# A change to a kernel

A Trainium2 kernel in raw Bass. Each change is traced through the code before it is run; then its result is given, and at the end why.

## The inputs

From the reference program:

~~~python
D_MODEL = 1024
BATCH = 1
SEQ = 512
DEPTH = 2
N_MIXERS = 4
F32 = jnp.float32
ROPE_THETA = 10000.0
DEEPNORM_ALPHA = (2.0 * DEPTH) ** 0.25
DEEPNORM_BETA = (8.0 * DEPTH) ** -0.25
LN_EPS = 1e-5
NEG_INF = -1e30
D_FF = ((8 * D_MODEL + 3 * 256 - 1) // (3 * 256)) * 256
RWKV_HEAD_DIM = 64
RWKV_HEADS = D_MODEL // RWKV_HEAD_DIM
RWKV_LORA_DECAY = 64
RWKV_LORA_ICLR = 64
RWKV_LORA_GATE = 128
RWKV_GN_EPS = 64e-5
GDN_HEAD_DIM = 128
GDN_HEADS = D_MODEL // GDN_HEAD_DIM
GDN_CONV = 4
GDN_CHUNK = 64
GDN_QKV = 3 * GDN_HEADS * GDN_HEAD_DIM
GDN_PROJ = 4 * GDN_HEADS * GDN_HEAD_DIM + 2 * GDN_HEADS
DIFF_HEADS = 8
DIFF_HEAD_DIM = D_MODEL // (2 * DIFF_HEADS)
ATTN_Q_BLOCK = 128
SWA_HEAD_DIM = 64
SWA_Q_HEADS = D_MODEL // SWA_HEAD_DIM
SWA_KV_HEADS = SWA_Q_HEADS // 8
SWA_WINDOW = 128
SWA_QKV = (SWA_Q_HEADS + 2 * SWA_KV_HEADS) * SWA_HEAD_DIM
D_MIX = D_MODEL
MLA_HEADS = 4
MLA_NOPE = 128
MLA_ROPE = 64
MLA_V = 128
Q_LORA = 384
KV_LORA = 256
ROPE_BASE = 10000.0
def setup_inputs(seed=0):
    out = dict(first_inputs(seed))
    for name, value in second_inputs(seed + 1).items():
        if name != "x":
            out[name + "_2"] = value
    return out
def setup_inputs(seed=0):
    import zlib
    import numpy as np
    out = dict(_drawn_inputs(seed))
    spreads = {}
    factors = {'rwkv_w1': 8.0,
     'rwkv_w2': 8.0,
     'rwkv_a0': 6.042,
     'rwkv_k_k': 3.654,
     'rwkv_gn_g': 8.0,
     'rwkv_gn_b': 8.0,
     'gdn_norm_g': 8.0,
     'g_qn_2': 8.0,
     'g_kvn_2': 8.0,
     's_pool_2': 8.0,
     'b_mconv_2': 8.0,
     'b_i_2': 41.834,
     'g_mh_2': 8.0,
     'b_fconv_2': 8.0}
    for name, (base, spread) in spreads.items():
        noise = np.random.default_rng([zlib.crc32(name.encode()), seed]).standard_normal(out[name].shape)
        drawn = base * np.exp(spread * noise) if base else spread * noise
        out[name] = jnp.asarray(drawn.astype(out[name].dtype))
    for name, factor in factors.items():
        out[name] = (out[name] * factor).astype(out[name].dtype)
    return out
~~~

## The kernel

This version passes the check below. Parts that the changes do not touch are left out, as marked.

~~~python
from contextlib import ExitStack
import concourse.bass as bass
import numpy as np
from concourse import mybir
F32 = mybir.dt.float32
F32R = mybir.dt.float32r
U32 = mybir.dt.uint32
ALU = mybir.AluOpType
ACT = mybir.ActivationFunctionType
AX_X = mybir.AxisListType.X
ds = bass.ds
P = 128
T = 512
D = 1024
KD = D // P
FF = 2816
KF = FF // P
C = 128
NC = T // C
# ... lines 20 to 42 left out
    spread8 = np.zeros((P, 8 * P))
# ... lines 44 to 61 left out
    at, where = 0, {}
# ... lines 63 to 67 left out
class Core:
# ... lines 69 to 73 left out
        self.const_sb = self.sb("const", [P, CONST_KEPT])
# ... lines 75 to 78 left out
        self.ps = ctx.enter_context(nc.psum_tensor("ps", [P, 8, 512], F32))
        self.col_at = {}
        self.n_cols = 0
        self.used = []
# ... lines 83 to 97 left out
        at = int(n * KD * T)
        if (at, dims) not in self.views:
# ... lines 100 to 102 left out
    def rounded_tiles(self, n, tiles=KD):
        return [self.rounded(n + k // KD, min(KD, tiles - k // KD * KD), T)[:, k % KD] for k in range(tiles)]
    def const(self, name, rows=P):
        at, n = CONST_AT[name]
        return self.const_sb[0:rows, at:at + n]
    def col(self, name, k=0, n=1):
        at = self.col_at[name] + k
        return self.cols[:, at:at + n]
    def semaphores(self, *names):
        self.count += 1
        for s in self.older:
            self.nc.release_semaphore(s)
        self.older, self.used = self.used, [self.nc.alloc_semaphore(f"{n}_{self.count}") for n in names]
        return self.used
    def clear_before(self, sp):
        for s in self.older:
            sp.sem_clear(s)
# ... lines 120 to 123 left out
            def _(sp):
                self.clear_before(sp)
CONST_KEPT = CONST_AT["cos"][0]
def turn_rows(core, loads, groups, extra_loads=(), clear=True):
    nc = core.nc
    rows = core.slot(8, len(groups), P)
    loaded, turned, copied = core.semaphores("rows_loaded", "rows_turned", "columns_copied")
    plan = []
    for g, group in enumerate(groups):
        at = 0
        first = core.n_cols
# ... lines 135 to 143 left out
        def _(sp):
            core.clear_before(sp)
            for dst, src in loads:
                sp.dma_start(dst, src).then_inc(loaded, 16)
            for g, at, n, view in plan:
                sp.dma_start(rows[at:at + n, g, :], view).then_inc(loaded, 16)
        @block.tensor
        def _(pe):
            pe.wait_ge(loaded, 16 * (len(plan) + len(loads)))
            for g, (first, n) in enumerate(groups):
                if g >= 2:
                    pe.wait_ge(copied, g - 1)
                nc.tensor.transpose(core.ps[:, g % 2, 0:n], rows[0:n, g, :],
                                    core.const("ident", n)[:, 0:n]).then_inc(turned, 1)
        @block.vector
        def _(dve):
            for g, (first, n) in enumerate(groups):
                dve.wait_ge(turned, g + 1)
                nc.vector.tensor_copy(core.cols[:, first:first + n], core.ps[:, g % 2, 0:n]).then_inc(copied, 1)
def load_x(core, x_dram):
    nc = core.nc
    rows = core.slot(0, 4, D)
    loaded, turned, copied = core.semaphores("x_loaded", "x_turned", "x_copied")
    with nc.Block() as block:
        @block.sync
        def _(sp):
            core.clear_before(sp)
            sp.dma_start(rows, x_dram.rearrange("o (a p) d -> p (o a) d", p=P)).then_inc(loaded, 16)
# ... lines 172 to 182 left out
        def _(dve):
            for k in range(KD):
                dve.wait_ge(turned, k + 1)
                nc.vector.tensor_copy(core.x[:, k], core.ps[:, k % 2]).then_inc(copied, 1)
# ... lines 187 to 198 left out
    last = nc.vector.tensor_scalar(acc, rows[:, 0], core.cond[:, 0:1], None, ALU.mult)
    for k in range(1, KD):
        dve.drain()
        last = nc.vector.scalar_tensor_tensor(acc, rows[:, k], core.cond[:, k:k + 1], acc, ALU.mult, ALU.add)
    return last
def modulation(core, layer, ada_w, blocks):
    nc = core.nc
    W = 512
    U = 2
    ring = core.slot(0, U, KD, W)
    acc = core.slot(4, U, W)
    loaded = core.semaphores("loaded_0", "loaded_1", "weighed", "summed", "cond_ready", "sums_done")
    weighed, summed, cond_ready, sums_done = loaded[2:]
# ... lines 212 to 214 left out
        def _(sp):
            core.clear_before(sp)
            for s in range(U):
                sp.dma_start(ring[:, s], view[:, :, s * W:(s + 1) * W]).then_inc(loaded[s], 16)
            with sp.Fori(1, blocks // U) as i:
                for s in range(U):
                    sp.wait_ge(weighed, (i - 1) * U + s + 1)
                    sp.dma_start(ring[:, s], view[:, :, ds(i * (U * W) + s * W, W)]).then_inc(loaded[s], 16)
        @block.scalar
        def _(act):
            nc.scalar.activation(core.cond[:], core.col("c", 0, KD), ACT.Silu).then_inc(cond_ready, 1)
# ... lines 226 to 249 left out
        self.layer, self.first, self.width, self.rounds = layer, first, width, rounds
        self.view = ada_w[layer].rearrange("(k p) n -> p k n", p=P)
        self.ring, self.acc = core.slot(ring_at, 2, KD, width), core.slot(acc_at, 2, width)
def layer_norm(core, gain, bias, summed=True):
    nc = core.nc
    z = core.x
    mean, rstd = core.stats[:, 0], core.stats[:, 1]
    square = core.slot(9, 2, T)
    (mean_summed, centred, squared, square_used, var_summed, root_ready, normed) = core.semaphores(
        "mean_summed", "centred", "squared", "square_used", "var_summed", "root_ready", "normed")
    with nc.Block() as block:
        @block.sync
        def _(sp):
            core.clear_before(sp)
# ... lines 264 to 277 left out
        def _(act):
            squares(core, act, square, centred, square_used, squared)
            act.wait_ge(var_summed, 1)
            nc.scalar.activation(rstd, rstd, ACT.Sqrt).then_inc(root_ready, 1)
            for k in range(KD):
                act.wait_ge(normed, k + 1)
                nc.scalar.activation(core.x[:, k], z[:, k], ACT.Identity, bias=core.col(bias, k), scale=core.col(gain, k))
# ... lines 285 to 298 left out
def squares(core, act, square, centred, square_used, squared, between=None):
# ... lines 300 to 306 left out
def modulate(core, layer, half, u, shifted=None):
# ... lines 308 to 312 left out
        def _(sp):
            core.clear_before(sp)
# ... lines 315 to 324 left out
def linear(core, weight, tiles, kt, rhs, ring, vector=None, scalar=None, U=2, parts=1, width=P):
# ... lines 326 to 328 left out
    loaded, done, freed = sems[:U], sems[U], sems[U + 1]
    assert tiles % U == 0
    n = tiles // U
    def drain(eng, each):
        with eng.Fori(0, n) as i:
            for s in range(U):
                eng.wait_ge(done, i * U + (U + s + 1))
                each(eng, i * U + s, [core.ps[:, s * parts + q] for q in range(parts)], s).then_inc(freed, 1)
    with nc.Block() as block:
        @block.sync
        def _(sp):
            core.clear_before(sp)
            with sp.Fori(0, n) as i:
                for s in range(U):
                    sp.wait_ge(done, i * U + (s + 1))
                    for q in range(parts):
                        sp.dma_start(ring[:, s * parts + q], weight(i * U + s, q)).then_inc(loaded[s], 16)
# ... lines 346 to 360 left out
            def _(dve):
                drain(dve, vector)
        if scalar is not None:
            @block.scalar
            def _(act):
                drain(act, scalar)
def columns(w, j, n=P):
    return w[:, ds(j * P, n)].rearrange("(k p) m -> p k m", p=P)
def products(core, tiles, kt, weight, rhs, ring_at, vector=None, scalar=None, make=None, parts=1, accumulate=False,
             U=4, extra=(), feed=None, split=True, twice=(), norm=None, square_at=None, sums=None, ride=None):
# ... lines 371 to 383 left out
    loaded = sems[:U]
# ... lines 385 to 389 left out
        mean, rstd = core.stats[:, 0], core.stats[:, 1]
# ... lines 391 to 427 left out
    with nc.Block() as block:
# ... lines 429 to 507 left out
        def _(act):
            if norm is not None:
# ... lines 510 to 516 left out
                for k in range(KD + 1):
                    if k < KD:
                        act.wait_ge(normed, k + 1)
                        nc.scalar.activation(core.x[:, k], core.x[:, k], ACT.Identity, bias=core.col(bias, k),
                                             scale=core.col(gain, k)).then_inc(scaled, 1)
# ... lines 522 to 584 left out
def residual(core, layer, half, w, rhs, ring_at, kt=KD, parts=1):
# ... lines 586 to 607 left out
def feed_forward(core, layer, norm, w_in, w_out, gate_first=True, conv=None, ride=None):
    nc = core.nc
    gq = 0 if gate_first else 1
    gate = core.stats
    h = core.slot(4.5, KF, T)
    def activate(act, j, banks, s, more):
# ... lines 614 to 616 left out
        else:
            act.wait_ge(convolved, j + 1)
            nc.scalar.activation(gate[:, s], gate[:, s], ACT.Silu,
                                 bias=core.cols[:, ds(j + conv[1], 1)]).then_inc(gated, 1)
# ... lines 621 to 634 left out
    residual(core, layer, 1, w_out, (h, core.rounded_tiles(0, KF), core.rounded_tiles(4.5, KF)), 7.25, kt=KF // 2, parts=2)
HR = 16
DECAY = float(np.exp(-0.5))
def rwkv_projections(core, A):
    nc = core.nc
    u, xx = core.slot(0, KD, T), core.slot(1, KD, T)
    mix = core.slot(2, 2, KD, T)
    rkv = core.slot(5, 3 * KD, T)
# ... lines 643 to 649 stand in the diff
        return nc.vector.scalar_tensor_tensor(mix[:, i % 2 if i > 2 else 0, k], xx[:, k], core.col("mu", i * KD + k), u[:, k],
                                              ALU.mult, ALU.add)
    loaded, mixed, summed = core.semaphores("lora_loaded", "mixed", "inner_summed")
    rank = {3: 64, 4: 64, 5: 128}
    with nc.Block() as block:
        @block.sync
        def _(sp):
            core.clear_before(sp)
            for i, name in ((3, "rwkv_w1"), (4, "rwkv_a1"), (5, "rwkv_g1")):
                sp.dma_start(down[i], A[name].rearrange("o (k p) m -> p (o k) m", p=P)).then_inc(loaded, 16)
            for i, name in ((3, "rwkv_w2"), (4, "rwkv_a2")):
                sp.dma_start(up[i], A[name].rearrange("o r n -> (o r) n")).then_inc(loaded, 16)
        @block.vector
        def _(dve):
            for i in (3, 4, 5):
                if i == 5:
                    dve.wait_ge(summed, 1)
                for k in range(KD):
                    lerp(dve, i, k).then_inc(mixed, 1)
        @block.tensor
        def _(pe):
            pe.wait_ge(loaded, 80)
            for i in (3, 4, 5):
                for k in range(KD):
                    pe.wait_ge(mixed, (i - 3) * KD + k + 1)
                    last = nc.tensor.matmul(core.ps[0:rank[i], i], down[i][:, k], mix[:, i % 2, k],
                                            start=k == 0, stop=k == KD - 1)
                last.then_inc(summed, 1)
        @block.scalar
        def _(act):
            for i, f in ((3, ACT.Tanh), (4, ACT.Identity), (5, ACT.Sigmoid)):
                act.wait_ge(summed, i - 2)
                nc.scalar.activation(inner[0:rank[i], i - 3], core.ps[0:rank[i], i], f)
    for m, name in enumerate("rkv"):
        products(core, KD, KD,
                 lambda j, q: A["rwkv_w_rkv"][0, m, :, ds(j * P, P)].rearrange("(k p) m -> p k m", p=P),
                 (mix[:, 0], core.rounded_tiles(3), core.rounded_tiles(2)), 8,
# ... lines 687 to 726 stand in the diff
    with nc.Block() as block:
        @block.sync
        def _(sp):
# ... lines 730 to 735 stand in the diff
            act.wait_ge(floored, 1)
            nc.scalar.activation(rows, rows, ACT.Sqrt).then_inc(rooted, 1)
            act.wait_ge(running, 1)
            act.wait_ge(bonus_summed, 1)
            nc.scalar.activation(t3, lw, ACT.Exp).then_inc(risen, 1)
            nc.scalar.activation(t4, lw, ACT.Exp, scale=-1.0).then_inc(fallen, 1)
            nc.scalar.activation(first[:], mid[:], ACT.Exp, scale=-1.0)
# ... lines 743 to 753 stand in the diff
                    pe.wait_ge(kk_done, i - 3)
                nc.tensor.matmul(core.ps[:, i % 4], core.const("spread16", HR)[:, i * P:(i + 1) * P], rows, start=True,
                                 stop=True).then_inc(spread, 1)
            for i in range(KD):
                pe.wait_ge(product, i + 1)
                last = nc.tensor.matmul(core.ps[0:HR, 4], core.const("heads16")[:, i * HR:(i + 1) * HR], t3[:, i],
                                        start=i == 0, stop=i == KD - 1)
            last.then_inc(bonus_summed, 1)
        @block.vector
# ... lines 763 to 768 stand in the diff
            dve.wait_ge(head_summed, 1)
            nc.vector.tensor_scalar(rows, core.ps[0:HR, 5], 1e-6, None, ALU.add).then_inc(floored, 1)
            dve.drain()
            nc.vector.tensor_tensor(k, k, t4, ALU.mult)
            dve.wait_ge(rooted, 1)
            nc.vector.reciprocal(rows, rows).then_inc(inverted, 1)
# ... lines 775 to 807 left out
def rwkv_chunks(core):
    nc = core.nc
    R, Aa, B, K, V = (core.slot(n, KD, T) for n in (5, 2, 1, 6, 7))
    HT = KD // 2
# ... lines 812 to 817 left out
    turned = core.slot(8, 2, 3, HT * C)
# ... lines 819 to 821 left out
    S = core.stats[:].rearrange("p a t -> p (a t)")[:, 0:KD * 64].rearrange("p (k v) -> p k v", k=KD)
# ... lines 823 to 829 left out
    ident = core.const("ident")
# ... lines 831 to 843 left out
        def _(sp):
            core.clear_before(sp)
# ... lines 846 to 1043 left out
        nc.vector.tensor_tensor(four(XT, g), core.const("ident").unsqueeze(1).to_broadcast([P, 4, C]), four(XT, g),
                                ALU.subtract).then_inc(seed_sb, 1)
# ... lines 1046 to 1065 left out
def rwkv_output(core, A):
# ... lines 1067 to 1069 left out
    sq = core.slot(4, 2, T)
    rows = core.slot(4, 4, T)[0:HR, 2]
# ... lines 1072 to 1078 left out
        def _(sp):
            core.clear_before(sp)
            sp.dma_start(g2, A["rwkv_g2"].rearrange("o r n -> (o r) n")).then_inc(loaded, 16)
# ... lines 1082 to 1107 left out
        def _(act):
            for k in range(KD):
                act.wait_ge(centred, k + 1)
                if k >= 2:
                    act.wait_ge(var_summed, k - 1)
                nc.scalar.activation(sq[:, k % 2], y[:, k], ACT.Square).then_inc(squared, 1)
            act.wait_ge(floored, 1)
            nc.scalar.activation(rows, rows, ACT.Sqrt).then_inc(rooted, 1)
# ... lines 1116 to 1143 left out
HG = 8
# ... lines 1145 to 1149 left out
        last = nc.vector.scalar_tensor_tensor(tmp[:, back:T], ps[:, 0:T - back], tap(taps - 1 - back), tmp[:, back:T],
                                              ALU.mult, ALU.add)
    return last
def gdn_projections(core, A):
# ... lines 1154 to 1165 left out
    def activate(act, j, banks, s, more):
        convolved, freed = more
        act.wait_ge(convolved, j + 1)
        return nc.scalar.activation(flat(qkv[:, ds(j, 1)]), tmp[:, s % 2], ACT.Silu)
    products(core, 3 * KD, KD, lambda j, q: columns(w, j), (u, high, low), 8, vector=convolve, scalar=activate,
# ... lines 1171 to 1184 stand in the diff
            core.clear_before(sp)
            sp.dma_start(wg, w[:, 4 * D:4 * D + 2 * HG].rearrange("(k p) m -> p k m", p=P)).then_inc(loaded, 16)
            sp.dma_start(alog, A["gdn_a_log"].rearrange("o h -> h o")).then_inc(loaded, 16)
# ... lines 1188 to 1219 stand in the diff
            dve.wait_ge(loaded, 48)
# ... lines 1221 to 1226 stand in the diff
            dve.drain()
            nc.vector.tensor_scalar(g, g, alog, -1.0, ALU.mult, ALU.mult)
            dve.drain()
            nc.vector.tensor_tensor_scan(gc, core.const("carry", HG), g, 0.0, ALU.mult, ALU.add).then_inc(cum, 1)
# ... lines 1231 to 1296 stand in the diff
    def tile8(slot, quarter):
        return core.area[:, slot, quarter * 1024:(quarter + 1) * 1024].rearrange("p (h t) -> p h t", h=HG)
    kq = core.slot(5, HG, 2, C)
    k_c, k_left = tile8(5, 2), tile8(5, 3)
    k_old, v_beta = core.slot(6, 2, HG, C), core.slot(6.5, 2, HG, C)
    left_t, upto = core.slot(7, 2, HG, C), core.slot(7.5, 2, HG, C)
    XT, X, W = core.slot(8, 2, HG, C), tile8(8, 2), tile8(8, 3)
# ... lines 1304 to 1315 stand in the diff
    def steps(eng, front, tail):
        front(0, 0, None)
        with eng.Fori(0, NC // 2 - 1) as i:
            front(i * 2 + 1, 1, (i * 2, 0))
            front(i * 2 + 2, 0, (i * 2 + 1, 1))
        front(NC - 1, 1, (NC - 2, 0))
        tail(NC - 1, 1)
    def pair(b):
        return core.ps[:, b:b + 2].rearrange("p b (h t) -> p (b h) t", h=4)
    def chunk(t, c):
        return t[:, :, ds(c * C, C)]
    with nc.Block() as block:
        @block.sync
        def _(sp):
            core.clear_before(sp)
# ... lines 1331 to 1340 left out
        def _(pe):
# ... lines 1342 to 1364 left out
                    last = nc.tensor.matmul(out(h), left_t[:, s, h], Z[:, h], start=True, stop=True)
                last.then_inc(s_ps, 1)
# ... lines 1367 to 1375 stand in the diff
                                                start=True, stop=True)
                    last.then_inc(spread, 1)
                if before is not None:
                    z_products(*before)
                pe.wait_ge(ready, n + 1)
                pe.wait_ge(staged, n + 1)
                for h in range(HG):
                    bank = core.ps[:, h // 2, (h % 2) * 2 * C:(h % 2 + 1) * 2 * C]
# ... lines 1384 to 1436 left out
        def _(dve):
            nc.vector.memset(S, 0.0).then_inc(s_new, 1)
            dve.drain()
            def new_state(n, s):
                dve.wait_ge(s_ps, n + 1)
                nc.vector.tensor_tensor(S, S, total[:, s].unsqueeze(2).to_broadcast([P, HG, C]), ALU.mult)
# ... lines 1443 to 1469 stand in the diff
                    here = slice(2 * b, 2 * b + 2)
                    nc.vector.tensor_tensor(strict[:, here], grams[:, :, 0], strict[:, here], ALU.mult)
                    nc.vector.tensor_tensor(upto[:, s, here], grams[:, :, 1], upto[:, s, here], ALU.mult).then_inc(gram_sb, 1)
                dve.drain()
                invert_start(core, dve, n, G, lambda g: four(strict, g), XT[:, s], *inverse)
                for lev in range(len(LEVELS)):
                    if before is not None and lev == 4:
                        new_state(*before)
# ... lines 1478 to 1500 stand in the diff
REST = LAT + ROPE
# ... lines 1502 to 1505 left out
def layer_projections(core, A, layer):
# ... lines 1507 to 1509 left out
    U = NPROJ // 2
    def feed(sp, ring, loaded, done):
        for j in range(NPROJ):
            if j >= U:
                sp.wait_ge(done, j + 1)
            to, into = ring[:, j % U], loaded[j % U]
# ... lines 1516 to 1525 left out
    at, n = CONST_AT[name]
    return core.slot(3, KD * T)[:, 3 * T + at - CONST_KEPT:3 * T + at - CONST_KEPT + n]
def heads_and_pool(core, A, layer):
# ... lines 1529 to 1536 left out
    sq = core.slot(9, 2, T)
    rstd = core.slot(9, KD, T)[:, 2:4]
    scale = float((NOPE + ROPE) ** -0.5)
# ... lines 1540 to 1542 left out
    wg = core.slot(4, KD * T)[:, 2304:2304 + KD * 2 * HM].rearrange("p (k m) -> p k m", k=KD)
    weights = core.slot(4, KD * T)[:, 2432:2432 + 6 * 64].rearrange("p (w k m) -> p w k m", w=3, k=2)
    bias = core.total[0:HM, 0:2]
    conv, mq, mk = core.slot(8, 2, T), core.slot(8, KD, T)[:, 2:4], core.slot(8, KD, T)[:, 4:6]
    mv = core.slot(8, KD * T)[:, 6 * T:6 * T + 4 * 256].rearrange("p (a n) -> p a n", a=4)
    li, xf, soft, B, F, M, floor = (core.m_rows[:, i] for i in range(7))
# ... lines 1549 to 1761 left out
def attentions(core):
# ... lines 1763 to 1774 left out
    sq, rstd = core.slot(4, KD, T)[:, 4:6], core.slot(4, KD, T)[:, 6:8]
# ... lines 1776 to 1782 left out
    with nc.Block() as block:
        @block.sync
        def _(sp):
            core.clear_before(sp)
# ... lines 1787 to 1825 left out
                nc.tensor.matmul(core.ps[0:HM, 7, a * P:T], core.const("pick8")[:, HG - 1 - h:HG - 1 - h + HM], g,
                                 start=n == 0, stop=n == len(items) - 1, skip_group_check=True).then_inc(m_used, 1)
            for h in range(HM):
                nc.tensor.matmul(core.ps[:, 2 + h], core.const("spread8", HM)[:, h * P:(h + 1) * P], M,
                                 start=True, stop=True).then_inc(m_peak_ps, 1)
# ... lines 1831 to 1881 left out
                nc.vector.tensor_tensor(w[:, a * P:(a + 1) * P], w[:, a * P:(a + 1) * P], core.const("upto"), ALU.mult)
# ... lines 1883 to 1925 left out
        def _(act):
            def rise(n):
                end = (items[n][1] + 1) * P
                top, total = (small[:, 3 * (n % 2) + i:3 * (n % 2) + i + 1] for i in range(2))
# ... lines 1930 to 1932 left out
            def m_rise(n):
                a = items[n][1]
                act.wait_ge(m_differ, n + 1)
                nc.scalar.activation(weight[:, n % 2, a * P:T], weight[:, n % 2, a * P:T], ACT.Exp,
                                     scale=-1.0).then_inc(m_risen, 1)
# ... lines 1938 to 1961 left out
def store_output(core, out):
    nc = core.nc
    rows = core.slot(0, 4, D)
    turned, copied, stored = core.semaphores("turned", "copied", "stored")
    with nc.Block() as block:
        @block.sync
        def _(sp):
            core.clear_before(sp)
            for a in range(4):
                sp.wait_ge(copied, 2 * (a + 1))
                sp.dma_start(out[0, a * P:(a + 1) * P, :], rows[:, a]).then_inc(stored, 16)
            sp.wait_ge(stored, 64)
# ... lines 1974 to 1985 left out
        def _(dve):
            for n in range(8):
                dve.wait_ge(turned, n + 1)
                nc.vector.tensor_copy(rows[:, n // 2, (n % 2) * 512:(n % 2 + 1) * 512], core.ps[:, n % 4]).then_inc(copied, 1)
def network(nc, A, const, out, stop=None):
    with ExitStack() as ctx:
        core = Core(nc, ctx, const)
        core.lora_inner = core.sb("lora_inner", [P, 3, T])
# ... lines 1994 to 2000 stand in the diff
            return ap.rearrange(pattern, **sizes)
        def vec(name, layer=0):
# ... lines 2003 to 2029 left out
        core.m_rows = core.slot(6, KD, T)[0:HM]
# ... lines 2031 to 2057 left out
        def _(sp):
            core.clear_before(sp)
        @block.vector
        def _(dve):
            nc.vector.tensor_scalar(core.one_less_k_a[:], core.col("k_a", 0, KD), -1.0, 1.0, ALU.mult, ALU.add)
_OUTS = [((1, T, D), "float32")]
def kernel(**inputs):
# ... lines 2065 to 2067 left out
    arrays, A = {}, {}
# ... lines 2069 to 2073 left out
        A[name] = nc.dram_tensor(f"in_{name}_dram", a.shape, mybir.dt.from_np(a.dtype), kind="ExternalInput").ap()
    arrays["const_dram"] = CONST
    const = nc.dram_tensor("const_dram", CONST.shape, F32, kind="ExternalInput").ap()
# ... lines 2077 to 2081 left out
~~~

## The check

Each version is built for the chip and then run in the instruction-level simulator with its race detector on. The run must end, and the outputs must be finite and agree with the reference within bounds. A version can fail by a data race, a semaphore race, a deadlock, NaN or inf, wrong values, a read of memory that it has not written, or a refusal by the build. The simulator fills memory that was never written with NaN and refuses most reads of bytes that still belong to an earlier tile.

## Change 1, to the kernel above

~~~diff
--- before.py
+++ after.py
@@ -643,7 +643,7 @@
     lora = core.slot(4, 4096)
     down = {3: lora[:, 0:512].rearrange("p (k m) -> p k m", k=KD), 4: lora[:, 512:1024].rearrange("p (k m) -> p k m", k=KD),
             5: lora[:, 1024:2048].rearrange("p (k m) -> p k m", k=KD)}
-    up = {3: lora[0:64, 2048:3072], 4: lora[0:64, 3072:4096]}
+    up = core.lora_up = {3: lora[0:64, 2048:3072], 4: lora[0:64, 3072:4096]}
     inner = core.lora_inner
     modulate(core, 0, 0, u, xx)
     def lerp(dve, i, k):
@@ -687,40 +687,15 @@
                  scalar=lambda act, j, banks, s, more: nc.scalar.copy(flat(rkv[:, ds(j + m * KD, 1)]), banks[0]),
                  make=lambda dve, k: lerp(dve, m, k),
                  ride=Ride(core, 0, A["ada_w"], (m + 1) * 2 * KD, 256, 2, 7, 4) if m < 2 else None)
-    lw, a = core.slot(0, KD, T), core.slot(1, KD, T)
-    summed, taken = core.semaphores("outer_summed", "banks_taken")
-    with nc.Block() as block:
-        @block.sync
-        def _(sp):
-            core.clear_before(sp)
-        @block.tensor
-        def _(pe):
-            for n in range(2 * KD):
-                which, k = 3 + n // KD, n % KD
-                if n >= 4:
-                    pe.wait_ge(taken, n - 3)
-                nc.tensor.matmul(core.ps[:, n % 4], up[which][:, k * P:(k + 1) * P], inner[0:64, which - 3],
-                                 start=True, stop=True).then_inc(summed, 1)
-        @block.scalar
-        def _(act):
-            for n in range(2 * KD):
-                k = n % KD
-                act.wait_ge(summed, n + 1)
-                nc.scalar.activation((lw if n < KD else a)[:, k], core.ps[:, n % 4], ACT.Sigmoid,
-                                     bias=core.col("w0" if n < KD else "a0", k)).then_inc(taken, 1)
-        @block.vector
-        def _(dve):
-            dve.wait_ge(taken, KD)
-            nc.vector.tensor_scalar(lw, lw, -DECAY, None, ALU.mult)
 def rwkv_decays(core):
     nc = core.nc
     lw, a, r, k, kk = (core.slot(n, KD, T) for n in (0, 1, 5, 6, 2))
     t3, t4 = core.slot(3, KD, T), core.slot(4, KD, T)
     mid, first, ends = core.mid, core.first, core.ends
     rows = core.bonus[:]
-    (k_scaled, squared, head_summed, floored, rooted, inverted, spread, kk_done, product, bonus_summed, running, risen,
+    (outer_summed, taken, k_scaled, squared, head_summed, floored, rooted, inverted, spread, kk_done, product, bonus_summed, running, risen,
      fallen, ends_risen) = core.semaphores(
-        "k_scaled", "squared", "head_summed", "floored", "rooted", "inverted", "spread", "kk_done", "bonus_product",
+        "outer_summed", "banks_taken", "k_scaled", "squared", "head_summed", "floored", "rooted", "inverted", "spread", "kk_done", "bonus_product",
         "bonus_summed", "running_sums", "risen", "fallen", "ends_risen")
     def by_chunk(t):
         return t.rearrange("p k (c t) -> p (k c) t", c=NC)
@@ -730,6 +705,10 @@
             core.clear_before(sp)
         @block.scalar
         def _(act):
+            for n in range(2 * KD):
+                act.wait_ge(outer_summed, n + 1)
+                nc.scalar.activation((a if n < KD else lw)[:, n % KD], core.ps[:, n % 4], ACT.Sigmoid,
+                                     bias=core.col("a0" if n < KD else "w0", n % KD)).then_inc(taken, 1)
             for i in range(KD):
                 act.wait_ge(k_scaled, i + 1)
                 nc.scalar.activation(t3[:, i], kk[:, i], ACT.Square).then_inc(squared, 1)
@@ -743,11 +722,18 @@
             nc.scalar.activation(ends[:], ends[:], ACT.Exp).then_inc(ends_risen, 1)
         @block.tensor
         def _(pe):
+            for n in range(2 * KD):
+                which, at = 4 - n // KD, n % KD
+                if n >= 4:
+                    pe.wait_ge(taken, n - 3)
+                nc.tensor.matmul(core.ps[:, n % 4], core.lora_up[which][:, at * P:(at + 1) * P],
+                                 core.lora_inner[0:64, which - 3], start=True, stop=True).then_inc(outer_summed, 1)
             for i in range(KD):
                 pe.wait_ge(squared, i + 1)
                 last = nc.tensor.matmul(core.ps[0:HR, 5], core.const("heads16")[:, i * HR:(i + 1) * HR], t3[:, i],
                                         start=i == 0, stop=i == KD - 1)
             last.then_inc(head_summed, 1)
+            pe.wait_ge(taken, 2 * KD)
             pe.wait_ge(inverted, 1)
             for i in range(KD):
                 if i >= 4:
@@ -763,6 +749,8 @@
         def _(dve):
             for i in range(KD):
                 nc.vector.tensor_scalar(kk[:, i], k[:, i], core.col("k_k", i), None, ALU.mult).then_inc(k_scaled, 1)
+            dve.wait_ge(taken, 2 * KD)
+            nc.vector.tensor_scalar(lw, lw, -DECAY, None, ALU.mult)
             for i in range(KD):
                 nc.vector.tensor_scalar(t4[:, i], a[:, i], core.col("k_a", i), core.one_less_k_a[:, i:i + 1],
                                         ALU.mult, ALU.add)
@@ -1171,14 +1159,22 @@
              make=modulated(core, 1, 0, u), extra=("convolved",), norm=("ln_g01", "ln_b01"), square_at=4)
     products(core, KD, KD, lambda j, q: w[:, ds(j * P + 3 * D, P)].rearrange("(k p) m -> p k m", p=P), (u, high, low), 8,
              scalar=lambda act, j, banks, s, more: nc.scalar.activation(flat(z[:, ds(j, 1)]), banks[0], ACT.Silu), split=False)
+def gdn_gates(core, A):
+    nc = core.nc
+    u, q, k = (core.slot(n, KD, T) for n in (0, 1, 2))
+    w = A["gdn_w_in"].rearrange("o k n -> (o k) n")
     wg = core.slot(5, KD, 2 * HG)
     small = core.slot(6, 2, 4)
     alog, dt = small[0:HG, 0, 0:1], small[0:HG, 1, 0:1]
     tmp = core.slot(7, 4, T)
     x, soft, pos, g = (tmp[0:HG, i] for i in range(4))
-    beta, gc, rise, fall = (core.gate_rows[:, i] for i in range(4))
-    loaded, summed, shifted, softened, powered, cum, gates_done, turned = core.semaphores(
-        "gates_loaded", "gates_summed", "shifted", "softened", "powered", "cumulated", "gates_done", "turned")
+    beta_k, gc, rise, fall = (core.gate_rows[:, i] for i in range(4))
+    q_norm, k_norm = core.norm_rows[:, 0], core.norm_rows[:, 1]
+    sq = core.slot(9, 2, T)
+    (loaded, summed, shifted, softened, powered, cum, turned, squared, square_used, floored, rooted, beta_ready,
+     inverted) = core.semaphores(
+        "gates_loaded", "gates_summed", "shifted", "softened", "powered", "cumulated", "turned", "squared", "square_used",
+        "floored", "rooted", "beta_ready", "inverted")
     with nc.Block() as block:
         @block.sync
         def _(sp):
@@ -1188,32 +1184,51 @@
             sp.dma_start(dt, A["gdn_dt_bias"].rearrange("o h -> h o")).then_inc(loaded, 16)
         @block.tensor
         def _(pe):
+            def norms(i):
+                for h in range(HG):
+                    pe.wait_ge(squared, i * HG + h + 1)
+                    nc.tensor.matmul(core.ps[0:HG, 3 + i], core.const("pick8")[:, HG - 1 - h:2 * HG - 1 - h],
+                                     sq[:, h % 2], start=h == 0, stop=h == HG - 1).then_inc(square_used, 1)
+            norms(0)
             pe.wait_ge(loaded, 48)
-            for q in range(2):
-                for k in range(KD):
-                    last = nc.tensor.matmul(core.ps[0:HG, q], wg[:, k, q * HG:(q + 1) * HG], u[:, k],
-                                            start=k == 0, stop=k == KD - 1)
-            last.then_inc(summed, 1)
+            for i in (1, 0):
+                for at in range(KD):
+                    last = nc.tensor.matmul(core.ps[0:HG, i], wg[:, at, i * HG:(i + 1) * HG], u[:, at],
+                                            start=at == 0, stop=at == KD - 1)
+                last.then_inc(summed, 1)
+            norms(1)
             pe.wait_ge(cum, 1)
-            for c in range(NC):
-                last = nc.tensor.transpose(core.ps[:, 2, c * HG:(c + 1) * HG], gc[:, c * C:(c + 1) * C],
-                                           core.const("ident", HG)[:, 0:HG])
+            pe.wait_ge(inverted, 1)
+            for i, rows in enumerate((gc, k_norm)):
+                for c in range(NC):
+                    last = nc.tensor.transpose(core.ps[:, 5 + i, c * HG:(c + 1) * HG], rows[:, c * C:(c + 1) * C],
+                                               core.const("ident", HG)[:, 0:HG])
             last.then_inc(turned, 1)
         @block.scalar
         def _(act):
-            act.wait_ge(summed, 1)
-            nc.scalar.activation(beta, core.ps[0:HG, 0], ACT.Sigmoid)
-            act.wait_ge(loaded, 48)
-            nc.scalar.activation(alog, alog, ACT.Exp)
-            act.wait_ge(shifted, 1)
-            nc.scalar.activation(soft, x, ACT.Abs)
-            act.drain()
-            nc.scalar.activation(soft, soft, ACT.Exp, scale=-1.0)
-            act.drain()
-            nc.scalar.activation(soft, soft, ACT.Ln, bias=1.0).then_inc(softened, 1)
+            for i, t in enumerate((k, q)):
+                for h in range(HG):
+                    at = i * HG + h
+                    if at >= 2:
+                        act.wait_ge(square_used, at - 1)
+                    nc.scalar.activation(sq[:, at % 2], t[:, h], ACT.Square).then_inc(squared, 1)
+                if i == 0:
+                    act.wait_ge(loaded, 48)
+                    nc.scalar.activation(alog, alog, ACT.Exp)
+                    act.wait_ge(shifted, 1)
+                    nc.scalar.activation(soft, x, ACT.Abs)
+                    act.drain()
+                    nc.scalar.activation(soft, soft, ACT.Exp, scale=-1.0)
+                    act.drain()
+                    nc.scalar.activation(soft, soft, ACT.Ln, bias=1.0).then_inc(softened, 1)
             act.wait_ge(cum, 2)
             nc.scalar.activation(rise, gc, ACT.Exp)
             nc.scalar.activation(fall, fall, ACT.Exp).then_inc(powered, 1)
+            act.wait_ge(summed, 2)
+            nc.scalar.activation(core.norm_rows[:, 2], core.ps[0:HG, 0], ACT.Sigmoid).then_inc(beta_ready, 1)
+            for i, rows in enumerate((k_norm, q_norm)):
+                act.wait_ge(floored, i + 1)
+                nc.scalar.activation(rows, rows, ACT.Sqrt).then_inc(rooted, 1)
         @block.vector
         def _(dve):
             dve.wait_ge(summed, 1)
@@ -1221,6 +1236,8 @@
             nc.vector.tensor_scalar(x, core.ps[0:HG, 1], dt, None, ALU.add).then_inc(shifted, 1)
             dve.drain()
             nc.vector.tensor_scalar(pos, x, 0.0, None, ALU.max)
+            dve.wait_ge(square_used, HG)
+            nc.vector.tensor_scalar(k_norm, core.ps[0:HG, 3], 1e-6, None, ALU.add).then_inc(floored, 1)
             dve.wait_ge(softened, 1)
             dve.drain()
             nc.vector.tensor_tensor(g, pos, soft, ALU.add)
@@ -1231,66 +1248,68 @@
             dve.drain()
             g3, f3 = (t.rearrange("p (c t) -> p c t", c=NC) for t in (gc, fall))
             nc.vector.tensor_tensor(f3, g3[:, :, C - 1:C].to_broadcast([HG, NC, C]), g3, ALU.subtract).then_inc(cum, 1)
+            dve.wait_ge(square_used, 2 * HG)
+            nc.vector.tensor_scalar(q_norm, core.ps[0:HG, 4], 1e-6, float(P), ALU.add, ALU.mult).then_inc(floored, 1)
+            dve.wait_ge(rooted, 1)
+            nc.vector.reciprocal(k_norm, k_norm).then_inc(inverted, 1)
+            dve.wait_ge(rooted, 2)
+            nc.vector.reciprocal(q_norm, q_norm)
+            dve.drain()
+            dve.wait_ge(beta_ready, 1)
+            nc.vector.tensor_tensor(beta_k, core.norm_rows[:, 2], k_norm, ALU.mult)
+            dve.wait_ge(powered, 1)
+            nc.vector.tensor_tensor(fall, fall, k_norm, ALU.mult)
             dve.wait_ge(turned, 1)
-            nc.vector.tensor_copy(core.gate_cols[:], core.ps[:, 2, 0:NC * HG])
-def head_norms(core, pairs, eps, mean):
-    nc = core.nc
+            nc.vector.tensor_copy(core.gate_cols[:], core.ps[:, 5, 0:NC * HG])
+            nc.vector.tensor_copy(core.norm_cols[:], core.ps[:, 6, 0:NC * HG])
+def gdn_output(core):
+    nc = core.nc
+    o, z = core.slot(0, KD, T), core.slot(4, KD, T)
+    q_norm, rows, q_square = (core.norm_rows[:, i] for i in range(3))
     sq = core.slot(9, 2, T)
-    squared, summed, floored, rooted = core.semaphores("squared", "summed", "floored", "rooted")
+    squared, summed, floored, rooted, inverted, spread, used = core.semaphores(
+        "squared", "summed", "floored", "rooted", "inverted", "spread", "used")
     with nc.Block() as block:
         @block.sync
         def _(sp):
             core.clear_before(sp)
         @block.scalar
         def _(act):
-            for n, (t, rows) in enumerate(pairs):
-                for h in range(HG):
-                    at = n * HG + h
-                    if at >= 2:
-                        act.wait_ge(summed, at - 1)
-                    nc.scalar.activation(sq[:, at % 2], t[:, h], ACT.Square).then_inc(squared, 1)
-            for n, (t, rows) in enumerate(pairs):
-                act.wait_ge(floored, n + 1)
-                nc.scalar.activation(rows, rows, ACT.Sqrt).then_inc(rooted, 1)
+            for h in range(HG):
+                if h >= 2:
+                    act.wait_ge(summed, h - 1)
+                nc.scalar.activation(sq[:, h % 2], o[:, h], ACT.Square).then_inc(squared, 1)
+            act.wait_ge(floored, 1)
+            nc.scalar.activation(rows, rows, ACT.Sqrt).then_inc(rooted, 1)
         @block.tensor
         def _(pe):
-            for n in range(len(pairs)):
-                for h in range(HG):
-                    at = n * HG + h
-                    pe.wait_ge(squared, at + 1)
-                    nc.tensor.matmul(core.ps[0:HG, n], core.const("pick8")[:, HG - 1 - h:2 * HG - 1 - h], sq[:, at % 2],
-                                     start=h == 0, stop=h == HG - 1).then_inc(summed, 1)
+            for h in range(HG):
+                pe.wait_ge(squared, h + 1)
+                nc.tensor.matmul(core.ps[0:HG, 4], core.const("pick8")[:, HG - 1 - h:2 * HG - 1 - h], sq[:, h % 2],
+                                 start=h == 0, stop=h == HG - 1).then_inc(summed, 1)
+            pe.wait_ge(inverted, 1)
+            for h in range(HG):
+                if h >= 4:
+                    pe.wait_ge(used, h - 3)
+                nc.tensor.matmul(core.ps[:, h % 4], core.const("spread8", HG)[:, h * P:(h + 1) * P], rows,
+                                 start=True, stop=True).then_inc(spread, 1)
         @block.vector
         def _(dve):
-            for n, (t, rows) in enumerate(pairs):
-                dve.wait_ge(summed, (n + 1) * HG)
-                nc.vector.tensor_scalar(rows, core.ps[0:HG, n], mean, eps, ALU.mult, ALU.add).then_inc(floored, 1)
-            for n, (t, rows) in enumerate(pairs):
-                dve.wait_ge(rooted, n + 1)
-                nc.vector.reciprocal(rows, rows)
-def spread_rows(core, jobs):
-    nc = core.nc
-    spread, used = core.semaphores("spread", "used")
-    with nc.Block() as block:
-        @block.sync
-        def _(sp):
-            core.clear_before(sp)
-        @block.tensor
-        def _(pe):
-            for n, (rows, use) in enumerate(jobs):
-                for h in range(HG):
-                    at = n * HG + h
-                    if at >= 4:
-                        pe.wait_ge(used, at - 3)
-                    nc.tensor.matmul(core.ps[:, at % 4], core.const("spread8", HG)[:, h * P:(h + 1) * P], rows,
-                                     start=True, stop=True).then_inc(spread, 1)
-        @block.vector
-        def _(dve):
-            for n, (rows, use) in enumerate(jobs):
-                for h in range(HG):
-                    at = n * HG + h
-                    dve.wait_ge(spread, at + 1)
-                    use(dve, h, core.ps[:, at % 4]).then_inc(used, 1)
+            nc.vector.tensor_tensor(q_square, q_norm, q_norm, ALU.mult)
+            for h in range(HG):
+                nc.vector.scalar_tensor_tensor(z[:, h], z[:, h], core.col("norm_g"), o[:, h], ALU.mult, ALU.mult)
+            dve.drain()
+            dve.wait_ge(summed, HG)
+            nc.vector.scalar_tensor_tensor(rows, core.ps[0:HG, 4], 1.0 / P, q_square, ALU.mult, ALU.mult)
+            dve.drain()
+            nc.vector.tensor_scalar(rows, rows, 1e-6, None, ALU.add).then_inc(floored, 1)
+            dve.wait_ge(rooted, 1)
+            nc.vector.reciprocal(rows, rows)
+            dve.drain()
+            nc.vector.tensor_tensor(rows, rows, q_norm, ALU.mult).then_inc(inverted, 1)
+            for h in range(HG):
+                dve.wait_ge(spread, h + 1)
+                nc.vector.tensor_tensor(o[:, h], z[:, h], core.ps[:, h % 4], ALU.mult).then_inc(used, 1)
 def gdn_chunks(core):
     nc = core.nc
     q, k, v, o = (core.slot(n, KD, T) for n in (1, 2, 3, 0))
@@ -1304,12 +1323,13 @@
     strict, Z = tile8(9, 0), tile8(9, 1)
     S = core.stats[:].rearrange("p a t -> p (a t)").rearrange("p (h t) -> p h t", h=HG)
     total = core.total[:, 0:2 * HG].rearrange("p (s h) -> p s h", s=2)
-    beta, gc, rise, fall = (core.gate_rows[:, i] for i in range(4))
+    beta_k, gc, rise, fall = (core.gate_rows[:, i] for i in range(4))
+    beta = core.norm_rows[:, 2]
     ident = core.const("ident")
     G = 2
-    (staged, spread, differ, decayed, ready, gram_ps, gram_sb, left_ps, left_sb, seed_sb, x_ps, x_sb, w_ps, w_sb, xw_ps,
+    (staged, spread, differ, keys_made, decayed, ready, gram_ps, gram_sb, left_ps, left_sb, seed_sb, x_ps, x_sb, w_ps, w_sb, xw_ps,
      x_new, xt_ps, xt_sb, xt_last_ps, xt_last, z_ps, z_sb, u_ps, u_sb, s_ps, s_new, o_ps, o_sb) = core.semaphores(
-        "staged", "spread", "differ", "decayed", "ready", "gram_ps", "gram_sb", "left_ps", "left_sb", "seed_sb", "x_ps",
+        "staged", "spread", "differ", "keys_made", "decayed", "ready", "gram_ps", "gram_sb", "left_ps", "left_sb", "seed_sb", "x_ps",
         "x_sb", "w_ps", "w_sb", "xw_ps", "x_new", "xt_ps", "xt_sb", "xt_last_ps", "xt_last", "z_ps", "z_sb", "u_ps",
         "u_sb", "s_ps", "s_new", "o_ps", "o_sb")
     inverse = (seed_sb, x_ps, x_sb, w_ps, w_sb, xw_ps, x_new, xt_ps, xt_sb, xt_last_ps, xt_last)
@@ -1367,9 +1387,11 @@
             def front(n, s, before):
                 if before is not None:
                     pe.wait_ge(xt_last, n * G)
-                for i, rows in enumerate((gc, beta, rise, fall)):
+                for i, rows in enumerate((gc, beta_k, rise, fall, beta)):
                     if i == 3:
                         pe.wait_ge(differ, n + 1)
+                    if i == 4:
+                        pe.wait_ge(keys_made, n + 1)
                     for h in range(HG):
                         last = nc.tensor.matmul(core.ps[:, 2 * (i % 3) + h // 4, (h % 4) * C:(h % 4 + 1) * C],
                                                 core.const("spread8", HG)[:, h * P:(h + 1) * P], rows[:, ds(n * C, C)],
@@ -1443,27 +1465,29 @@
                 dve.drain()
                 nc.vector.tensor_tensor(S, S, pair(6), ALU.add).then_inc(s_new, 1)
             def front(n, s, before):
-                dve.wait_ge(spread, n * 4 + 1)
+                dve.wait_ge(spread, n * 5 + 1)
                 for h in range(HG):
                     last = nc.vector.tensor_scalar(upto[:, s, h], pair(0)[:, h], core.gate_cols[:, ds(n * HG + h, 1)], 0.0,
                                                    ALU.subtract, ALU.min)
                 last.then_inc(differ, 1)
-                dve.wait_ge(spread, n * 4 + 2)
-                nc.vector.tensor_tensor(kq[:, :, 0], chunk(k, n), pair(2), ALU.mult)
-                nc.vector.tensor_tensor(v_beta[:, s], chunk(v, n), pair(2), ALU.mult)
-                dve.drain()
-                dve.wait_ge(spread, n * 4 + 3)
+                dve.wait_ge(spread, n * 5 + 2)
+                nc.vector.tensor_tensor(kq[:, :, 0], chunk(k, n), pair(2), ALU.mult).then_inc(keys_made, 1)
+                dve.drain()
+                dve.wait_ge(spread, n * 5 + 3)
                 nc.vector.scalar_tensor_tensor(k_old[:, s], kq[:, :, 0], -1.0, pair(4), ALU.mult, ALU.mult)
                 nc.vector.tensor_copy(total[:, s], pair(4)[:, :, C - 1])
                 dve.wait_ge(staged, n + 1)
                 nc.vector.tensor_tensor(chunk(q, n), chunk(q, n), pair(4), ALU.mult)
-                dve.wait_ge(spread, n * 4 + 4)
-                nc.vector.tensor_tensor(k_left, chunk(k, n), pair(0), ALU.mult).then_inc(ready, 1)
+                dve.wait_ge(spread, n * 5 + 4)
+                nc.vector.tensor_tensor(k_left, chunk(k, n), pair(0), ALU.mult)
+                dve.wait_ge(spread, n * 5 + 5)
+                nc.vector.tensor_tensor(v_beta[:, s], chunk(v, n), pair(2), ALU.mult).then_inc(ready, 1)
                 dve.wait_ge(decayed, n + 1)
-                nc.vector.tensor_tensor(strict, upto[:, s], core.const("upper").unsqueeze(1).to_broadcast([P, HG, C]), ALU.mult)
-                dve.drain()
-                nc.vector.tensor_tensor(upto[:, s], upto[:, s], core.const("upto").unsqueeze(1).to_broadcast([P, HG, C]), ALU.mult)
-                dve.drain()
+                for mask, to in (("upper", strict), ("upto", upto[:, s])):
+                    for h in range(HG):
+                        nc.vector.scalar_tensor_tensor(to[:, h], upto[:, s, h], core.norm_cols[:, ds(n * HG + h, 1)],
+                                                       core.const(mask), ALU.mult, ALU.mult)
+                    dve.drain()
                 for b in range(4):
                     dve.wait_ge(gram_ps, n * 4 + (b + 1))
                     grams = core.ps[:, b].rearrange("p (h w t) -> p h w t", h=2, w=2)
@@ -1478,23 +1502,12 @@
                     invert_update(core, dve, n, G, lev, X, XT[:, s], W, *inverse)
             steps(dve, front, new_state)
 def gdn_mixer(core, A):
-    nc = core.nc
     gdn_projections(core, A)
-    q, k, o, z = (core.slot(n, KD, T) for n in (1, 2, 0, 4))
-    head_norms(core, [(q, core.norm_rows[:, 0]), (k, core.norm_rows[:, 1])], 1e-6, 1.0)
-    spread_rows(core, [
-        (core.norm_rows[:, 0], lambda dve, h, bank: nc.vector.scalar_tensor_tensor(
-            q[:, h], q[:, h], float(P) ** -0.5, bank, ALU.mult, ALU.mult)),
-        (core.norm_rows[:, 1], lambda dve, h, bank: nc.vector.tensor_tensor(k[:, h], k[:, h], bank, ALU.mult))])
+    gdn_gates(core, A)
     gdn_chunks(core)
-    head_norms(core, [(o, core.norm_rows[:, 0])], 1e-6, 1.0 / P)
-    def gate(dve, h, bank):
-        nc.vector.scalar_tensor_tensor(o[:, h], o[:, h], core.col("norm_g"), z[:, h], ALU.mult, ALU.mult)
-        dve.drain()
-        return nc.vector.tensor_tensor(o[:, h], o[:, h], bank, ALU.mult)
-    spread_rows(core, [(core.norm_rows[:, 0], gate)])
+    gdn_output(core)
     residual(core, 1, 0, A["gdn_w_out"].rearrange("o k n -> (o k) n"),
-             (o, core.rounded_tiles(2), core.rounded_tiles(0)), 8)
+             (core.slot(0, KD, T), core.rounded_tiles(2), core.rounded_tiles(0)), 8)
 Q_LORA, KV_LORA, NOPE, ROPE, HM = 384, 256, 128, 64, 4
 KQ, KKV = Q_LORA // P, KV_LORA // P
 LAT = Q_LORA + KV_LORA
@@ -1994,7 +2007,7 @@
         core.mid, core.first, core.ends = (core.sb(n, [P, KD * NC]) for n in ("mid", "first", "ends"))
         core.bonus = core.sb("bonus", [HR, T])
         core.gate_rows = core.slot(9, KD, T)[0:HG, 4:8]
-        core.gate_cols, core.total = core.first, core.mid
+        core.gate_cols, core.norm_cols, core.total = core.first, core.ends, core.mid
         core.norm_rows = core.lora_inner[0:HG]
         core.one_less_k_a = core.sb("one_less_k_a", [P, KD])
         def rows(ap, pattern, **sizes):
~~~

### Trace

1. Hunks in order.
- `up` is also kept as `core.lora_up` (slot 4, columns 2048 to 4095, rows 0:64).
- The outer-product block leaves `rwkv_projections`. Its matmuls (banks 0-3), sigmoids and `-DECAY` scaling enter `rwkv_decays` with two new semaphores, a0 first.
- `gdn_gates` is new: the gates plus the q and k norms, banks 0, 1, 3, 4, 5, 6, slot 9 columns 0 to 1023, `norm_rows` 0-2, `norm_cols`.
- `head_norms` and `spread_rows` go, and `gdn_output` enters (banks 0-4).
- `gdn_chunks` spreads five rows instead of four, adds `keys_made`, and masks with `norm_cols`.
- `norm_cols` aliases `core.ends`.

2. Outer products. PE at n=0..3 writes banks 0-3. At n=4 it waits `taken` 1, at n=9 it waits 6, at n=15 it waits 12; each means that activation n-4, the last reader of the bank, is done. ACT waits `outer_summed` n+1. For n=0, `which`=4, the bias is a0 and the target is `a`; for n=8, `which`=3, w0, `lw`. `lora_inner[0:64, which - 3]` gives 1 and 0, the tiles that Identity and Tanh wrote. The pairing is right.

3. Does `t4` (all of slot 4) overwrite `lora_up` while PE still reads it? DVE's first `t4` write follows `dve.wait_ge(taken, 2 * KD)`. The 16th `taken` follows the 16th `outer_summed`, so all 16 matmuls are complete. Before that DVE writes only `kk` in slot 2. The rides in the projections put accumulators at slot 4 with 2 x 256 columns, below 2048, if the last two arguments are ring and accumulator places, as the `Ride` lines suggest. The old block read the same bytes after the same rides. Calls between the two functions in `network` are left out.

4. Is `lw` safe for its own-engine reader? The Trainium skill's VectorE page warns that a same-engine read-after-write is not safe by order alone. The scaling of `lw` is followed by the `t4` loop, `floored`, then `dve.drain()`. The running sums lie below that drain, in left-out lines. `a` is read after `taken` 16. ACT reads `lw` only after `running`.

5. Banks 0-3 again in the decays: the spread matmuls for i<4 have no `kk_done` wait, but `pe.wait_ge(taken, 2 * KD)` precedes them. The head sums use bank 5. ACT finishes the 16 sigmoids, then waits `k_scaled`, which DVE raises before its own wait on `taken`. There is no cycle. Sixteen names match sixteen targets.

6. `gdn_gates`, the walk for progress. ACT squares k into `sq[:, at % 2]`; at=2 waits `square_used` 1, at=7 waits 6. PE `norms(0)` accumulates in bank 3 to `square_used` 8. PE then waits `loaded` 48 and does bank 1 (`summed` 1), then bank 0 (`summed` 2). DVE takes bank 1 and raises `shifted`; ACT goes on to `softened`, then squares q: at=8 waits 7, at=15 waits 14. PE `norms(1)` fills bank 4. DVE meanwhile writes `k_norm` (`floored` 1) and passes `softened`, then `cum` 1 and 2. ACT passes `cum` 2, `summed` 2, `floored` 1, and gives `rooted` 1. DVE reaches `square_used` 16 and `floored` 2 before it waits on `rooted`. PE's wait on `inverted` and DVE's on `turned` come last. Every wait has an earlier source.

7. Bank collisions in that block: DVE reads bank 3 while PE is in 0 or 4. DVE reads bank 1 after `summed` 1, when PE moves to 0. ACT reads bank 0 after `summed` 2. Bank 4 is read after count 16, when PE moves to 5 and 6. Both copies follow `turned`, raised by the last transpose; the TensorE page states that matmuls complete in program order. No bank has two engines.

8. Memory: `sq` is columns 0-1023 of slot 9, while `gate_rows` is columns 2048-4095. `norm_rows` 2 holds beta, rows 0 and 1 the norms, inside `[P, 3, T]`. `norm_cols` is `[P, 32]`, and NC * HG = 32. `beta_k` reads `k_norm` after the reciprocal and a drain, and after `beta_ready`. `fall` is multiplied after `powered`. PE reads `k_norm` after `inverted` 1 and nobody changes it afterwards. `u` as slot 0 rests on left-out lines; `o` taking slot 0 later, with q, k, v and z in 1-4, fits that.

9. Chunk spreads. i=0 uses banks 0,1; i=1 uses 2,3; i=2 uses 4,5; i=3 uses 0,1 after `differ`; i=4 uses 2 * (4 % 3) = 2,3 after `keys_made`. DVE reads `pair(2)` for the keys and raises `keys_made` n+1, so beta cannot overwrite `beta_k` early. `v_beta` waits for spread 5n+5. For n=0, 1, 3 the counts begin at 1, 6, 16 and PE issues five increments per chunk. `ready` now sits on `v_beta`, the last reader of `pair(2)`, so grams in banks 0-3 come after every spread read. Is there a cycle? PE's fifth spread precedes `z_products` and needs only DVE's key product, which needs spread 2. None is seen. ACT's lines here are left out; its decay step is tied to `differ` and `decayed`.

10. Is `v_beta[:, s]` overwritten under a reader? It has two sets, and its write moved later within the front. The reader of chunk n-2 is behind `z_products(n-2)` in front n-1, before this spread. That closes it.

11. Values. Raw k now needs its norm everywhere. The key of the rhs gets `beta_k`, `k_old` derives from it, and `k_left` gets `fall * k_norm`. In the gram the other k stands on partitions: `upto` subtracts `gate_cols` per partition, so the partition index is the key position, and `norm_cols[:, n*HG+h]` holds exactly that position's norm. `(upto * col) * mask` is the order of `scalar_tensor_tensor`. Both masks apply it once: `strict` reads unscaled `upto`, a drain follows, then `upto` is scaled in place and drained. `v_beta` uses plain beta.

12. The q norm. `(sum + 1e-6) * 128`, root and reciprocal give the old norm times P^-0.5. q enters linearly, so the true output is o times `q_norm`. `gdn_output` forms sum/P * `q_norm`² + 1e-6, root, reciprocal, times `q_norm`: exactly the rms factor with the right epsilon. Rows 1 and 2 are overwritten only after the chunks are finished.

13. `gdn_output` order: z becomes z * norm_g * o, then a drain. `q_square` is drained before use, and `rows` has a drain or a semaphore wait between each step. The write of `o[:, h]` follows `spread`, behind `inverted`, `rooted` and all ACT squares. Spread matmul h=4 waits `used` 1, h=7 waits 4; bank 4 is apart. Operands start at partition 0, with one PSUM tensor per instruction. Residual takes slot 0 as before.

14. Removed helpers: no printed line calls `head_norms` or `spread_rows` any more; left-out functions cannot be checked. Each remaining block calls `clear_before` once per `semaphores` call, so the rotation holds.

15. Weighing: no fault was found. The riskiest new access is the second use of banks 2,3 by beta, closed by `pe.wait_ge(keys_made, n + 1)`; next is `t4` over `lora_up`, closed by `dve.wait_ge(taken, 2 * KD)`. The remaining doubt is in left-out lines. The forecast is that the version should pass.

Verdict before the run: it passes the check (chance of passing: 87 in 100).

### Result

The version passed the check.

## Why change 1 passed

A near version failed with a data race:

~~~text
RaceCondition: Single-core race (core 0)
READ(lora_inner) without proper synchronization with prior op WRITE(lora_inner) which is DVE instruction #1488, but this READ is only synchronized with DVE instructions through #1487.
Prior Instruction I-10078 : DVE TensorTensor out=[dt.float32@lora_inner_set+1024:[[1536, 8], [1, 512]]] in=[dt.float32@lora_inner_set:[[1536, 8], [1, 512]], dt.float32@lora_inner_set:[[1536, 8], [1, 512]]] op=AluOpType.mult 
[cut]
~~~

From that version to this one (the hunks that bear on the fault; 6 others are left out):

~~~diff
--- before.py
+++ after.py
@@ -1299,4 +1299,5 @@
             for h in range(HG):
                 nc.vector.scalar_tensor_tensor(z[:, h], z[:, h], core.col("norm_g"), o[:, h], ALU.mult, ALU.mult)
+            dve.drain()
             dve.wait_ge(summed, HG)
             nc.vector.scalar_tensor_tensor(rows, core.ps[0:HG, 4], 1.0 / P, q_square, ALU.mult, ALU.mult)
~~~

The place most easily broken is `q_square` in `gdn_output`. DVE writes it with `nc.vector.tensor_tensor(q_square, q_norm, q_norm, ALU.mult)`, runs eight `z[:, h]` products, and then reads it in the `scalar_tensor_tensor` that makes `rows`. The only wait on that path, `dve.wait_ge(summed, HG)`, counts PE matmuls and says nothing about DVE's own write. In this version `dve.drain()` stands after the `z` loop and orders the pair.

The near version lacks that drain. Its message names a DVE multiply writing `lora_inner_set+1024` with both inputs at `lora_inner_set`. With rows of 512, this is `norm_rows[:, 2]` made from `norm_rows[:, 0]` twice, which is exactly the `q_square` line. The reader is cut from the message; it is likely the `rows` instruction, the only printed reader of `q_square`.

The deciding rule comes from the message: a read must be synchronized with the earlier write, and ordering through #1487 does not cover #1488. The skill's VectorE page agrees that issue order does not make a read-after-write on the same engine safe. It also reports that one intervening DVE op removed the stale read in its measurements. Here eight intervene, so the missing drain may be harmless on a chip (not run). Six other hunks between the two versions are not printed, and the near version's values were not run to an answer.

The trace in hindsight. The forecast was right. Step 13 decided it: it saw that the `z` products end in a drain and that `q_square` is drained before use, the very point where the near version raced. Recounted: 16 names and 16 targets in `rwkv_decays`, spread counts starting at 1, 6 and 16 for chunks 0, 1 and 3, and 32 columns for `norm_cols`.

Step 3 rested on a guess about the `Ride` places, step 4 on left-out running sums, step 8 on `u` in slot 0, step 9 on the left-out ACT lines and step 10 on left-out readers of `v_beta`. The pass settles these for the simulator's check only.

To carry over. When a fused block makes a small operand on VectorE and a later VectorE instruction reads it, look for a drain or a wait on the producer between the two; a wait on another engine's count, or unrelated instructions in between, did not satisfy the race detector here.
